# A change to a kernel

A Trainium2 kernel in Tile for eight cores. Each change is traced through the code before it is run; then its result is given, and at the end why.

## The inputs

From the reference program:

~~~python
D_MODEL = 1024
BATCH = 1
SEQ = 1024
DEPTH = 1
ML_H = 4
ML_HD = D_MODEL // 8
ML_W = ML_H * ML_HD
ML_CONV = 4
ML_CHUNK = 64
ATT_H = 8
ATT_KV = 2
ATT_HD = 64
ATT_W = ATT_H * ATT_HD
WINDOW = 128
ATT_BLOCK = WINDOW
ROPE_THETA = 10000.0
MIX_W = ML_W + ATT_W
IN_COLS = 4 * ML_W + 2 * ML_H + ATT_W + 2 * ATT_KV * ATT_HD
D_FF = 2816
FFN_CONV = 3
N_MOD = 6
RMS_EPS = 1e-6
kernel_name = "hybrid_mlstm_swa_convffn_layer"
_drawn_inputs = setup_float32
def setup_float32(seed: int = 0) -> dict:
    key = jax.random.key(0)
    ks = jax.random.split(key, 24)
    f32 = jnp.float32
    nrm = lambda k, shp, s: jax.random.normal(k, shp, f32) * s
    gain = lambda k, shp: 1.0 + 0.05 * jax.random.normal(k, shp, f32)
    L = DEPTH
    f_bias = jnp.linspace(3.0, 6.0, ML_H, dtype=f32)[None, :] + nrm(ks[7], (L, ML_H), 0.1)
    return {
        "x": nrm(ks[0], (BATCH, SEQ, D_MODEL), 1.0),
        "c": nrm(ks[1], (BATCH, D_MODEL), 1.0),
        "w_ada": nrm(ks[2], (L, D_MODEL, N_MOD * D_MODEL), 0.5 * D_MODEL ** -0.5),
        "b_ada": nrm(ks[3], (L, N_MOD * D_MODEL), 0.02),
        "pre_mix_g": gain(ks[4], (L, D_MODEL)),
        "w_in": nrm(ks[5], (L, D_MODEL, IN_COLS), D_MODEL ** -0.5),
        "ml_conv_w": nrm(ks[6], (L, ML_CONV, 2 * ML_W), ML_CONV ** -0.5),
        "ml_conv_b": nrm(ks[8], (L, 2 * ML_W), 0.02),
        "ml_i_b": nrm(ks[9], (L, ML_H), 0.1),
        "ml_f_b": f_bias,
        "ml_norm_g": gain(ks[10], (L, ML_H, ML_HD)),
        "attn_sinks": nrm(ks[11], (L, ATT_H), 1.0),
        "attn_norm_g": gain(ks[12], (L, ATT_W)),
        "w_out": nrm(ks[13], (L, MIX_W, D_MODEL), MIX_W ** -0.5),
        "post_mix_g": gain(ks[14], (L, D_MODEL)),
        "pre_ffn_g": gain(ks[15], (L, D_MODEL)),
        "w_up": nrm(ks[16], (L, D_MODEL, 2 * D_FF), D_MODEL ** -0.5),
        "ffn_conv_w": nrm(ks[17], (L, FFN_CONV, 2 * D_FF), FFN_CONV ** -0.5),
        "ffn_conv_b": nrm(ks[18], (L, 2 * D_FF), 0.02),
        "w_down": nrm(ks[19], (L, D_FF, D_MODEL), D_FF ** -0.5),
        "post_ffn_g": gain(ks[20], (L, D_MODEL)),
    }
def setup_float32(seed=0):
    import zlib
    import numpy as np
    out = dict(_drawn_inputs(seed))
    spreads = {}
    factors = {'pre_mix_g': 3.941,
     'ml_conv_b': 64.0,
     'ml_i_b': 200.0,
     'ml_norm_g': 7.908,
     'attn_sinks': 22.9,
     'attn_norm_g': 4.366,
     'post_mix_g': 4.058,
     'pre_ffn_g': 2.942,
     'ffn_conv_b': 7.449,
     'post_ffn_g': 4.208}
    for name, (base, spread) in spreads.items():
        noise = np.random.default_rng([zlib.crc32(name.encode()), seed]).standard_normal(out[name].shape)
        drawn = base * np.exp(spread * noise) if base else spread * noise
        out[name] = __import__('jax').numpy.asarray(drawn.astype(out[name].dtype))
    for name, factor in factors.items():
        out[name] = (out[name] * factor).astype(out[name].dtype)
    return out
def setup_inputs():
    return {k: jnp.asarray(v).astype(jnp.bfloat16) for k, v in setup_float32(0).items()}
~~~

## The kernel

This version passes the check below. Parts that the changes do not touch are left out, as marked.

~~~python
import math
import numpy as np
import ml_dtypes
import concourse.bass as bass
from concourse import mybir
from concourse.replica_groups import get_dma_mask_from_physical, logical_to_physical_core_id
BF = mybir.dt.bfloat16
F32 = mybir.dt.float32
I32 = mybir.dt.int32
ET = mybir.EngineType
OP = mybir.AluOpType
AF = mybir.ActivationFunctionType
AX = mybir.AxisListType
NEG = -1e30
EPS = 1e-6
LN_S = math.log(0.25 / math.sqrt(128.0))
def input_shard_spec():
    return {
        "w_down": (None, "hbm", None),
        "w_ada": (None, ("core_a", "core_b", "hbm"), None),
        "c": (None, ("core_a", "core_b", "hbm")),
    }
def _consts():
# ... lines 24 to 26 left out
    bfc[:, 0:128] = eye
    bfc[:, 128:256] = np.where(s[:, None] <= s[None, :], 0.0, NEG)
    kj = np.arange(256)[None, :]
    rel = s[:, None] + 128 - kj
# ... lines 31 to 39 left out
    for b in range(8):
        kt[b, :, 0:128] = eye
        kt[b, :, 148:276] = rope[128 * b:128 * b + 128]
        kt[b, :, 276:404] = rope[128 * b + 128:128 * b + 256]
        am = np.where(ok & (kj >= 128) if b == 0 else ok, 0.0, NEG).astype(ml_dtypes.bfloat16)
        kt[b, :, 404:532] = am.view(np.float32)
        pc = kt[b, :, 128:148]
        pc[:, 0] = 1.0 if b > 0 else 0.0
        pc[:, 1] = 1.0 if b % 2 == 0 else 0.0
        for j in range(8):
            pc[:, 2 + j] = 1.0 if 6 - j < b else 0.0
            pc[:, 10 + j] = 0.0 if 6 - j < b else NEG
    return kt.reshape(1024, 532), bfc.astype(ml_dtypes.bfloat16)
def _peer(arm, r):
    ph = logical_to_physical_core_id(arm.logical - arm.logical % 8 + r, 0)
    me = int(arm) % 128
    return dict(pid=ph % 8, routing_id=arm.pa.rid, dma_engine_mask=get_dma_mask_from_physical(me, ph))
def _from(arm, r):
    ph = logical_to_physical_core_id(arm.logical - arm.logical % 8 + r, 0)
    return bin(get_dma_mask_from_physical(ph, int(arm) % 128)).count("1")
def kernel(tc, ins, outs):
# ... lines 61 to 65 left out
    V, S, G, T = nc.vector, nc.scalar, nc.gpsimd, nc.tensor
    dep = mybir.DependencyInfo(mybir.DependencyClass.Sync, mybir.DependencyReason.DATA)
    def x2d(n):
        a = ins[n]
        return a.rearrange("o a b -> (o a) b")
    with tc.sbuf_pool(name="sb", bufs=1) as sb, tc.psum_pool(name="ps", bufs=1) as ps:
        def st(shape, dt, name, tag=None):
            return sb.tile(shape, dt, name=name, tag=tag or name)
        def pt(shape=(128, 512), dt=F32, tag="b", bufs=4, name="pb"):
            return ps.tile(list(shape), dt, name=name, tag=tag, bufs=bufs)
        def rsqrt(y, x, bias, scale=1.0):
            t = sb.tile([128, 4], F32, name="lt", tag="lt", bufs=2)[:, 0:x.shape[1]]
            S.activation(t, x, AF.Ln, bias=bias, scale=scale)
            S.activation(y, t, AF.Exp, scale=-0.5)
# ... lines 80 to 86 left out
        gath = st([128, 4, 7, 256], BF, "gath")
        warm = st([128, 512], BF, "warm")
        stf = stall[:].rearrange("p a b -> p (a b)").bitcast(F32)
        V.memset(halo1[:], 0.0)
        V.memset(halo2[:], 0.0)
        G.memset(stf[:, 1000:1862], 0.0)
        V.memset(stf[:, 0:1000], 0.0)
        V.memset(warm[:], 0.0)
        rows5 = [st([128, 128], BF, n) for n in ("ah", "al", "nMh", "nMl", "E2r")]
        for t_ in rows5:
# ... lines 97 to 102 left out
        epsc = st([128, 1], F32, "epsc")
        zr = st([4, 128], F32, "zr")
        lnS = st([128, 1], F32, "lnS")
        hxo = st([128, 8, 132], BF, "hxo")
# ... lines 107 to 110 left out
        V.memset(lnS[:], LN_S)
        V.memset(zr[:], 0.0)
        V.memset(hxo[:, :, 0:2], 0.0)
        V.memset(hxo[:, :, 130:132], 0.0)
# ... lines 115 to 120 left out
        def ld(t, src, eng=None):
            return (eng or nc.sync).dma_start(out=t, in_=src)
        with tc.manual_schedule(engines={ET.PE, ET.Activation, ET.DVE, ET.Pool, ET.SP}), \
             tc.collective(replica_groups=[list(range(8))],
# ... lines 125 to 127 left out
            A_ = nc.scalar
# ... lines 129 to 131 left out
            ld(wa1[:], wada[:, 0:2048])
            S.preload_act_table_set("natural_log_exp_and_others")
            ld(cvec[:], ins["c"].rearrange("o k -> k o"), A_)
            cb = st([128, 256], BF, "cb")
# ... lines 136 to 162 left out
            am = kt[:, 404:532].bitcast(BF)
            pc = kt[:, 128:148]
            bif = st([4, 2], BF, "bif")
            chain = []
            def bulk(t, src):
                d = ld(t, src)
                if len(chain) >= 3:
                    tc.add_manual_dep(d.ins, chain[-3].ins.name, dep, reason="pace")
                chain.append(d)
            wi = {"v": wi_v}
            def load_wi(nm, lo, n):
                t = st([128, 8, n], BF, "wi_" + nm)
                wi[nm] = t
                for i in range(n // 256):
                    bulk(t[:, :, i * 256:(i + 1) * 256], win[:, :, lo + i * 256:lo + (i + 1) * 256])
            def load_main():
                bulk(wi_v[:, 4:8, 0:256], win[:, 4:8, 1024:1280])
                bulk(wi_v[:, :, 256:512], win[:, :, 1280:1536])
                for d in chain:
                    tc.add_manual_dep(d.ins, m1mm.ins.name, dep, reason="pace")
                ld(kt[:, 0:148], d_kt[bass.ds(pid * 128, 128), 0:148])
                load_wi("k", 512, 512)
                ld(kt[:, 148:532], d_kt[bass.ds(pid * 128, 128), 148:532])
                load_wi("kv", 2568, 256)
                load_wi("a", 2056, 512)
                load_wi("q", 0, 512)
            def load_main2():
                load_wi("o", 1536, 512)
                n0 = len(chain)
                for i in range(2):
                    bulk(wa2[:, i * 2048:(i + 1) * 2048], wada[:, 2048 + i * 2048:4096 + i * 2048])
                for m in smc:
                    tc.add_manual_dep(chain[n0 - 1].ins, m.ins.name, dep, reason="pace")
                for i in (2, 3, 0, 1):
                    bulk(wo[:, 2 * i:2 * i + 2, :], wov[:, 2 * i:2 * i + 2, :])
            wa2 = st([128, 4096], BF, "wa2")
            wo = st([128, 8, 1024], BF, "wo")
            wov = x2d("w_out").rearrange("(k p) n -> p k n", p=128)
            wupv = x2d("w_up").rearrange("(k p) n -> p k n", p=128)
            wu = {}
            def load_wu(j, tag):
                n = 256 if j < 5 else 128
                t = st([128, 8, 2, n], BF, f"wu{j}", tag)
                wu[j] = t
                for gv in range(2):
                    bulk(t[:, :, gv, :], wupv[:, :, bass.ds(cc_ * 1408 + gv * 2816 + j * 256, n)])
            wd = {}
            wdv = x2d("w_down").rearrange("(k p) n -> p k n", p=128)
            def load_wd(j, tag):
                n = 4 if j < 2 else 3
                t = st([128, 4, 1024], BF, f"wd{j}", tag)
                wd[j] = t
                for i in range(0, n, 2):
                    m = min(n, i + 2)
                    bulk(t[:, i:m, :], wdv[:, 4 * j + i:4 * j + m, :])
            pw = pt(tag="y")
            def fill(t, n):
                for _ in range(n):
                    T.matmul(t, warm[:, 0:128], warm[:], start=True, stop=True)
            def warmup(n):
                fill(pw[:], n)
            warmup(5)
            ce = st([128, 1], F32, "ce")
            S.activation(ce[:], cvec[:], AF.Exp, scale=-1.0)
            V.tensor_scalar_add(ce[:], ce[:], 1.0)
            V.reciprocal(ce[:], ce[:])
            cact = st([128, 1], BF, "cact")
            V.tensor_tensor(cact[:], cvec[:], ce[:], OP.mult)
            pm = pt(tag="y")
            m1mm = None
            for j in range(16):
                mm = T.matmul(pm[:, j:j + 1], wa1[:, j * 128:(j + 1) * 128], cact[:], start=True, stop=True)
                m1mm = mm
            m1p = st([128, 16], F32, "m1p")
            V.tensor_copy(m1p[:], pm[:, 0:16])
            inc = cx.remote_dma_broadcast_einops(mod1[:], m1p[:], remote_sem=s_m1, repeat="R p f -> S p R f")
            load_main()
            ld(bif[:, 0:1], ins["ml_i_b"].rearrange("o h -> h o"), G)
            ld(bif[:, 1:2], ins["ml_f_b"].rearrange("o h -> h o"), G)
            ld(crC[0:8, :], rows("post_mix_g"), G)
            ld(crC[8:16, :], rows("pre_ffn_g"), G)
            ld(crC[16:24, :], rows("post_ffn_g"), G)
            cx.wait_inc(s_m1, inc, acquire=[mod1[:]])
            ssx = st([128, 2], F32, "ssx")
            rx = st([128, 2], F32, "rx")
            junk = st([128, 1024], BF, "junk")
            xso = st([128, 1024], BF, "xso", "S2c")
            xsh = st([128, 1024], BF, "xsh", "S2d")
            S.activation(junk[:], xo[:], AF.Square, accum_out=ssx[:, 1:2])
            rsqrt(rx[:, 1:2], ssx[:, 1:2], epsc[:], 1.0 / 1024)
            S.activation(junk[:], xh[:], AF.Square, accum_out=ssx[:, 0:1])
            pca = pt(dt=BF, shape=(128, 1024), tag="y")
            T.transpose(pca[:, 0:56], crA[:], ident[0:56, 0:56])
            cA = st([128, 56], F32, "cA")
            V.tensor_copy(cA[:], pca[:, 0:56])
            warmup(2)
            V.tensor_scalar_mul(xso[:], xo[:], rx[:, 1:2])
            rsqrt(rx[:, 0:1], ssx[:, 0:1], epsc[:], 1.0 / 1024)
            dq = st([128, 32, 128], BF, "dq", "S8")
            def build_dq(tiles, eng):
                for i in tiles:
                    for tap in range(4):
                        c_ = tap * 8 + i
                        if eng is G:
                            G.tensor_tensor(dq[:, c_, :], ident, ccol[:, c_:c_ + 1].to_broadcast([128, 128]), OP.mult)
                        else:
                            V.tensor_scalar_mul(dq[:, c_, :], ident, ccol[:, c_:c_ + 1])
            AB1 = st([128, 16], F32, "AB1")
            V.tensor_reduce(AB1[:], mod1[:].rearrange("p r f -> p f r"), AX.X, OP.add)
            V.tensor_tensor(AB1[:], AB1[:], cA[:, 8:24], OP.add)
            V.scalar_tensor_tensor(AB1[:, 8:16], AB1[:, 8:16], 1.0, cA[:, 0:8], OP.add, OP.mult)
            phs = []
            def x_t(xs_):
                for k4 in range(2):
                    ph = pt(dt=BF, shape=(128, 1024))
                    for kk in range(4):
                        k = 4 * k4 + kk
                        T.transpose(ph[:, kk * 128:(kk + 1) * 128], xs_[:, k * 128:(k + 1) * 128], ident)
                    phs.append(ph)
            x_t(xso)
            pcc = pt(dt=BF, shape=(128, 1024), tag="y")
            T.transpose(pcc[:, 0:48], crow[0:48, :], ident[0:48, 0:48])
            ccol = st([128, 48], F32, "ccol")
            V.tensor_copy(ccol[:], pcc[:, 0:48])
            hT = st([128, 8, 256], BF, "hT", "S4")
            def h_evac(own):
                for kk in range(4):
                    for k4 in range(2):
                        k = 4 * k4 + kk
                        dst = hT[:, k, own * 128:own * 128 + 128]
                        src = phs[(0 if own else 2) + k4][:, kk * 128:(kk + 1) * 128]
                        if k4 == 0:
                            V.tensor_scalar(dst, src, AB1[:, 8 + k:9 + k], AB1[:, k:k + 1], OP.mult, OP.add)
                        else:
                            S.activation(dst, src, AF.Identity, bias=AB1[:, k:k + 1], scale=AB1[:, 8 + k:9 + k])
            h_evac(1)
            build_dq((4, 5, 6, 7), G)
            V.tensor_scalar_mul(xsh[:], xh[:], rx[:, 0:1])
            pg = pt(tag="y")
            pv = pt(tag="y")
            def v_mm(n0, k):
                T.matmul(pv[:, n0 * 256:n0 * 256 + 256], hT[:, k, 128:256], wi["v"][:, k, n0 * 256:n0 * 256 + 256], start=k == 0, stop=k == 7)
            for k in (0, 4, 1, 5, 2, 6, 3, 7):
                T.matmul(pg[:, 0:8], hT[:, k, 128:256], wg[:, k, :], start=k == 0, stop=k == 7)
                v_mm(0, k)
            gsb = st([128, 8], F32, "gsb")
            V.tensor_copy(gsb[:], pg[:, 0:8])
            x_t(xsh)
            for k in range(8):
                v_mm(1, k)
            h_evac(0)
            pgT = pt(shape=(128, 4, 128), tag="y")
            for gi in (1, 0):
                T.transpose(pgT[0:4, gi, :], gsb[:, gi * 4:gi * 4 + 4], identf)
            bfc_ = st([4, 2], F32, "bfc")
            V.tensor_copy(bfc_[:], bif[:])
            row = lambda n: st([4, 128], F32, n)
            fr, fn, ir, ge, Fr, ar, Mr = (row(n) for n in ("fr", "fn", "ir", "ge", "Fr", "ar", "Mr"))
            V.tensor_scalar_add(fr[:], pgT[0:4, 1, :], bfc_[:, 1:2])
            V.scalar_tensor_tensor(fn[:], fr[:], -1.0, fr[:], OP.mult, OP.max)
            S.activation(ge[:], fn[:], AF.Exp, scale=-1.0)
            S.activation(ge[:], ge[:], AF.Ln, bias=1.0)
            V.scalar_tensor_tensor(fr[:], fr[:], 0.0, ge[:], OP.min, OP.subtract)
            V.tensor_tensor_scan(Fr[:], fr[:], zr[:], 0.0, OP.add, OP.add)
            V.tensor_scalar_add(ir[:], pgT[0:4, 0, :], bfc_[:, 0:1])
            V.tensor_tensor(ar[:], ir[:], Fr[:], OP.subtract)
            V.tensor_tensor_scan(Mr[:], ar[:], ar[:], NEG, OP.max, OP.max)
            S.preload_act_table_set("exp_and_others")
            qkT = st([128, 8, 128], BF, "qkT", "S2d")
            wie = st([128, 8, 132], BF, "pre")
            def qk_proj(base, jps=(0, 1)):
                for jp in jps:
                    pu = pt(shape=(128, 2, 256))
                    for jj in range(2):
                        qk_mm(base, jp, jj, pu)
                    qk_cp(base, jp, pu)
            def qk_mm(base, jp, jj, pu):
                j = 2 * jp + jj
                for k in range(8):
                    T.matmul(pu[:, jj, 0:131], wi["q" if base == 0 else "k"][:, k, j * 128:(j + 1) * 128], hT[:, k, 125:256], start=k == 0, stop=k == 7)
            def qk_cp(base, jp, pu):
                i = base + 2 * jp
                V.tensor_scalar_mul(wie[:, i:i + 2, 0:3], pu[:, :, 0:3], pc[:, 0:1])
                (S.copy if jp == (base == 0) else V.tensor_copy)(wie[:, i:i + 2, 3:131], pu[:, :, 3:131])
            def qk_conv(base, mm_only=False):
                pq_ = pt(shape=(128, 4, 128))
                for j in range(4):
                    i = base + j
                    T.matmul(pq_[:, j, :], crow[:], ident[:, 32 + i:33 + i].to_broadcast([128, 128]), start=True, stop=False)
                    for tap in range(4):
                        T.matmul(pq_[:, j, :], dq[:, tap * 8 + i, :], wie[:, i, tap:tap + 128], start=False, stop=tap == 3)
                if mm_only:
                    return pq_
                qk_silu(base, pq_)
            thq = []
            def qk_silu(base, pq_, both=True):
                th = sb.tile([128, 4, 128], F32, name="th", tag="rp1", bufs=1)
                S.activation(th[:], pq_[:], AF.Tanh, scale=0.5)
                if both:
                    V.scalar_tensor_tensor(qkT[:, base:base + 4, :], th[:], 1.0, pq_[:], OP.add, OP.mult)
                else:
                    thq.append(th)
            def gate_cols():
                pT_ = pt(tag="y")
                id4 = identf[0:4, 0:4]
                T.matmul(pT_[:, 12:16], Mr[:, 127:128].to_broadcast([4, 128]), id4, start=True, stop=True)
                T.matmul(pT_[:, 16:20], Fr[:, 127:128].to_broadcast([4, 128]), id4, start=True, stop=True)
                T.transpose(pT_[:, 0:4], ar[:], id4)
                T.transpose(pT_[:, 4:8], Mr[:], id4)
                T.transpose(pT_[:, 8:12], Fr[:], id4)
                return pT_
            qk_proj(4)
            S.copy(vaug[:, :, 0:128], pv[:].rearrange("p (h d) -> p h d", h=4))
            pq4 = qk_conv(4, True)
            pT_ = gate_cols()
            T.transpose(pT_[:, 256:512].bitcast(BF)[:, 0:24], crC[:], ident[0:24, 0:24])
            GC = st([128, 20], F32, "GC")
            V.tensor_copy(GC[:], pT_[:, 0:20])
            cC = st([128, 24], F32, "cC")
            acol, MF, AFt = GC[:, 0:4], GC[:, 4:12], GC[:, 12:20]
            wsb = st([128, 4], F32, "wsb")
            V.tensor_tensor(wsb[:], acol, AFt[:, 0:4], OP.subtract)
            S.activation(wsb[:], wsb[:], AF.Exp, bias=lnS[:])
            stm = st([128, 532], BF, "stm")
            V.tensor_copy(stm[:, 516:532].bitcast(F32), AFt)
            wv = st([128, 4, 129], BF, "wv")
            V.tensor_copy(ah, ar[:])
            V.tensor_tensor(al, ar[:], ah, OP.subtract)
            V.tensor_tensor(wv[:], vaug[:], wsb[:].unsqueeze(2).to_broadcast([128, 4, 129]), OP.mult)
            qk_silu(4, pq4)
            V.tensor_copy(cC[:], pT_[:, 256:512].bitcast(BF)[:, 0:24])
            pkv = pt(shape=(128, 2, 256))
            def kv_proj(i):
                for k in range(8):
                    T.matmul(pkv[:, i, :], hT[:, k, i * 128:(i + 1) * 128], wi["kv"][:, k, :], start=k == 0, stop=k == 7)
            kv_proj(0)
            kv_proj(1)
            S.copy(va[:, :, :, 0:64], pkv[:, :, 128:256].rearrange("p t (h d) -> p t h d", h=2))
            ktok = st([128, 512], BF, "ktok")
            pk = pt(dt=BF, shape=(128, 1024), tag="y")
            for h in range(4):
                T.transpose(pk[:, h * 128:(h + 1) * 128], qkT[:, 4 + h, :], ident)
            S.copy(ktok[:], pk[:, 0:512])
            def q_proj():
                pq = pt()
                for k in range(8):
                    T.matmul(pq[:, 0:256], hT[:, k, 128:256], wi["a"][:, k, len(pqs) * 256:(len(pqs) + 1) * 256], start=k == 0, stop=k == 7)
                pqs.append(pq)
# ... lines 411 to 413 left out
            for i in range(2):
                pC = pt(shape=(128, 2, 256), tag="y")
                for hh in range(2):
                    h = 2 * i + hh
                    T.matmul(pC[:, hh, 0:129], ktok[:, h * 128:(h + 1) * 128], wv[:, h, :], start=True, stop=True)
                smc.append(S.copy(stm[:, i * 258:(i + 1) * 258].rearrange("p (h d) -> p h d", h=2), pC[:, :, 0:129]))
            load_main2()
            frow = st([88, 128], BF, "frow")
            fcw = x2d("ffn_conv_w")
            def load_frow():
                for tap in range(3):
                    for gv in range(2):
                        i = (tap * 2 + gv) * 11
                        ld(frow[i:i + 11, :], fcw[tap:tap + 1, bass.ds(ccg * 1408 + gv * 2816, 1408)].rearrange("o (k p) -> (o k) p", p=128), G)
                for gv in range(2):
                    i = 66 + gv * 11
                    ld(frow[i:i + 11, :], ins["ffn_conv_b"][:, bass.ds(ccg * 1408 + gv * 2816, 1408)].rearrange("o (k p) -> (o k) p", p=128), G)
# ... lines 431 to 444 left out
            t1 = sb.tile([128, 2, 2, 64], F32, name="rp1", tag="rp1", bufs=1)
            t2 = sb.tile([128, 2, 2, 64], F32, name="rp2", tag="rp2", bufs=1)
# ... lines 447 to 452 left out
            for g in range(2):
# ... lines 454 to 456 left out
                t1 = sb.tile([128, 4, 64], F32, name="rq1", tag=f"rq1{g}", bufs=1)
                t2 = sb.tile([128, 4, 64], F32, name="rq2", tag=f"rq2{g}", bufs=1)
# ... lines 459 to 467 left out
            for i in range(2):
                T.transpose(ptk[:, i * 128:(i + 1) * 128], kr[:, i, :, :].rearrange("p g d -> p (g d)"), ident)
            S.copy(kaT[:], ptk[:, 0:256])
            psc = {}
            def masks():
                for p in range(2):
                    for g in range(2):
                        pb = pt(shape=(128, 2, 256), tag="y")
                        psc[p, g] = pb
                        T.matmul(pb[:], ident, am[:].unsqueeze(1).to_broadcast([128, 2, 256]), start=True, stop=False)
            masks()
            pu0 = pt(shape=(128, 2, 256))
            qk_mm(0, 0, 0, pu0)
            ptq = pt(dt=BF, shape=(128, 1024), tag="b")
            for i in range(4):
                T.transpose(ptq[:, i * 128:(i + 1) * 128], qr[:, i, :, :].rearrange("p g d -> p (g d)"), ident)
            qk_mm(0, 0, 1, pu0)
            S.copy(qaT[:], ptq[:, 0:512].rearrange("p (i t) -> p i t", i=4))
            nsk = st([128, 2, 4], F32, "nsk")
            V.tensor_scalar_mul(nsk[:], sink[:].rearrange("p (g i) -> p g i", g=2), -1.0)
            mx, nm, esk = (st([128, 2, 4], F32, n) for n in ("mx", "nm", "esk"))
            pr = st([128, 2, 4, 256], BF, "pr", "S4b")
            for (p, g), pb in psc.items():
                for ii in range(2):
                    T.matmul(pb[:, ii, :], qaT[64 * g:64 * g + 64, 2 * p + ii, :], kaT[64 * g:64 * g + 64, :], start=False, stop=ii == 1)
            qk_cp(0, 0, pu0)
            pu1 = pt(shape=(128, 2, 256))
            for jj in range(2):
                qk_mm(0, 1, jj, pu1)
            sAF = stall[:, :, 516:532].bitcast(F32).rearrange("p j f -> p f j")
            Ax = st([128, 4, 8], F32, "Ax")
            Mp = st([128, 4], F32, "Mp")
            flat = lambda t: t[:].rearrange("p h j -> p (h j)")
            for p in range(2):
                c2 = slice(2 * p, 2 * p + 2)
                for g in range(2):
                    V.reduce_max(mx[:, g, c2], psc[p, g][:], AX.X)
                    if (p, g) == (0, 1):
                        V.tensor_scalar_mul(wie[:, 2:4, 0:3], pu1[:, :, 0:3], pc[:, 0:1])
                    if (p, g) == (1, 1):
                        V.tensor_tensor(Sx[:, :, 0:7], sAF[:, 4:8, :], pc[:, 2:9].unsqueeze(1).to_broadcast([128, 4, 7]), OP.mult)
                    V.scalar_tensor_tensor(nm[:, g, c2], mx[:, g, c2], -0.125, nsk[:, g, c2], OP.mult, OP.min)
            V.tensor_tensor_scan(flat(Sc), flat(rst), flat(Sx), 0.0, OP.mult, OP.add)
            V.tensor_tensor(Ae[:, :, 0:7], sAF[:, 0:4, :], pc[:, 10:17].unsqueeze(1).to_broadcast([128, 4, 7]), OP.add)
            V.tensor_tensor(Ax[:], Ae[:], Sc[:], OP.add)
            V.reduce_max(Mp[:], Ax[:], AX.X)
            for p in range(2):
                for g in range(2):
                    for ii in range(2):
                        i = 2 * p + ii
                        S.activation(pr[:, g, i, :], psc[p, g][:, ii, :], AF.Exp, bias=nm[:, g, i:i + 1], scale=0.125)
                    if (p, g) == (0, 0):
                        S.copy(wie[:, 2:4, 3:131], pu1[:, :, 3:131])
            pm2 = pt()
            pq_ = qk_conv(0, True)
            pTs = st([128, 4, 2, 2, 128], BF, "pTs", "wi_kv")
            load_wu(0, None)
            load_wd(0, "wi_k")
            load_wu(1, None)
            load_wu(2, None)
            V.tensor_tensor(Ax[:], Ax[:], Mp[:].unsqueeze(2).to_broadcast([128, 4, 8]), OP.subtract)
            Axb = st([128, 4, 8], BF, "Axb")
            S.activation(Axb[:], Ax[:], AF.Exp)
            qs = {}
            def carry_i(j, eng):
                q_ = sb.tile([128, 4, 128], BF, name="qs", tag="qs", bufs=7)
                eng.tensor_tensor(q_[:], ident.unsqueeze(1).to_broadcast([128, 4, 128]), Axb[:, :, j:j + 1].to_broadcast([128, 4, 128]), OP.mult)
                qs[j] = q_
            def p_t(i, en):
                pp = pt(dt=BF, shape=(128, 1024), tag="y")
                for g in range(2):
                    for kb in range(2):
                        T.transpose(pp[:, (g * 2 + kb) * 128:(g * 2 + kb + 1) * 128], pr[:, g, i, kb * 128:(kb + 1) * 128], ident)
                if i == 1:
                    T.transpose(pp[:, 512:600], frow[:], ident[0:88, 0:88])
                (S.copy if en is S else V.tensor_copy)(pTs[:, i, :, :, :].rearrange("p g k t -> p (g k t)"), pp[:, 0:512])
                return pp
            for j in (0, 1):
                carry_i(j, G)
            p_t(0, V)
# ... lines 548 to 550 left out
            Mt = st([128, 4], F32, "Mt")
            V.tensor_tensor(Mt[:], MF[:, 0:4], Mp[:], OP.max)
            V.tensor_copy(fcol[:], pfr[:, 512:600])
            V.scalar_tensor_tensor(em2[:], MF[:, 4:8], -1.0, Mt[:], OP.mult, OP.subtract)
            V.tensor_scalar_min(em2[:], em2[:], 40.0)
            V.tensor_tensor(esk[:], nm[:], nsk[:], OP.subtract)
            qk_silu(0, pq_, False)
            po = pt()
            def o_mm(ks):
                for k in ks:
                    T.matmul(po[:], hT[:, k, 128:256], wi["o"][:, k, :], start=k == 0, stop=k == 7)
            o_mm(range(2))
            pE = pt(shape=(128, 4, 128))
            T.matmul(pE[0:4, 0, 0:1], Mp[:], identf[:, 0:1], start=True, stop=True)
            o_mm(range(2, 4))
            p_t(2, S)
# ... lines 567 to 569 left out
            Mtr = st([4, 128], F32, "Mtr")
            V.tensor_scalar_max(Mtr[:], Mr[:], Mpr[:, 0:1])
            V.tensor_scalar_mul(nMh, Mtr[:], -1.0)
            V.scalar_tensor_tensor(nMl, Mtr[:], -1.0, nMh, OP.mult, OP.subtract)
            S.activation(E2r, Mtr[:], AF.Exp, bias=Mpr[:, 0:1], scale=-1.0)
            V.scalar_tensor_tensor(qkT[:, 0:4, :], thq[0][:], 1.0, pq_[:], OP.add, OP.mult)
# ... lines 576 to 578 left out
            for j in range(32):
                T.matmul(pm2[:, j:j + 1], wa2[:, j * 128:(j + 1) * 128], cact[:], start=True, stop=True)
            m2p = st([128, 32], F32, "m2p")
            V.tensor_copy(m2p[:], pm2[:, 0:32])
# ... lines 583 to 593 left out
            DT = st([128, 4, 128], BF, "DT")
            pD = pt(shape=(128, 4, 128))
            sel = [ident[:, h:h + 1].to_broadcast([128, 128]) for h in range(4)]
            T.matmul(pD[:], ident, cmask.unsqueeze(1).to_broadcast([128, 4, 128]), start=True, stop=False)
            for h in range(4):
                for t_ in rows5[0:2]:
# ... lines 600 to 603 left out
            for h in range(4):
                T.matmul(pE[:, h, :], sel[h], rows5[4][:], start=True, stop=True)
            oat = st([128, 2, 4, 64], F32, "oat")
            rd = st([128, 2, 4], F32, "rd")
# ... lines 608 to 614 left out
            V.tensor_tensor(qE[:], qkT[:, 0:4, :], pE[:], OP.mult)
            G.tensor_scalar(em2[:], em2[:], EPS, 1e-36, OP.mult, OP.max)
            sg = st([128, 4, 128], BF, "sg")
            S.activation(sg[:], po[:].rearrange("p (h d) -> p h d", h=4), AF.Tanh, scale=0.5)
            S.preload_act_table_set("natural_log_exp_and_others")
            S.activation(DT[:], pD[:], AF.Exp, bias=lnS[:])
            ssa = st([128, 1], F32, "ssa")
# ... lines 622 to 628 left out
            for h in range(4):
                T.matmul(pS[:, h * 128:(h + 1) * 128], qkT[:, 4 + h, :], qkT[:, h, :], start=True, stop=True)
            sD = st([128, 4, 128], BF, "sD")
            cst = st([128, 4, 129], BF, "cst")
# ... lines 633 to 646 left out
            V.tensor_copy(cst[:, 0:2, :], pCs[0][:, :, 0:129])
            S.copy(cst[:, 2:4, :], pCs[1][:, :, 0:129])
            yb = [slice(0, 512), slice(512, 896), slice(896, 1024)]
            qs_ = [slice(256 * q, 256 * q + 256) for q in range(4)]
# ... lines 651 to 654 left out
            for h in range(4):
                T.matmul(pden[:, h:h + 1], sD[:, h, :], vaug[:, h, 128:129], start=True, stop=False)
                T.matmul(pden[:, h:h + 1], qE[:, h, :], cst[:, h, 128:129], start=False, stop=True)
            AB2 = st([128, 32], F32, "AB2")
            V.tensor_reduce(AB2[:], mod2[:].rearrange("p r f -> p f r"), AX.X, OP.add)
# ... lines 660 to 664 left out
            def out_mm(hf, js=range(4), qr_=range(4)):
                kq = [(hf * 4 + j, q) for j in js for q in qr_]
                for k, q in kq if hf else sorted(kq, key=lambda t: t[1]):
                    T.matmul(py[q][:], hcT[:, k, :], wo[:, k, qs_[q]], start=k == 4, stop=k == 3)
            for h in range(4):
# ... lines 670 to 676 left out
            V.scalar_tensor_tensor(d2[:], dn[:], EPS, dn[:], OP.mult, OP.mult)
            V.tensor_tensor(d2[:], d2[:], em2[:], OP.max)
            numS = st([128, 4, 128], BF, "numS")
            for h in range(4):
# ... lines 681 to 684 left out
            rsqrt(rm[:], d2[:], 0.0)
            S.copy(m2b[:], pc2[0:32, 0:128])
            V.tensor_tensor(numS[:, 2:4, :], pN[1][:, :, 0:128], sg[:, 2:4, :], OP.mult)
            for h in (0, 1, 2):
                V.tensor_scalar_mul(hcat[:, h, :], numS[:, h, :], rm[:, h:h + 1])
            for h in (3,):
                S.mul(hcat[:, h, :], numS[:, h, :], rm[:, h:h + 1])
            def gain_rows(gi, base, nb, cp):
                p_ = pt()
                for j in range(4):
                    r = base + nb * 4 + j
                    T.matmul(p_[:, j * 128:(j + 1) * 128], ident[0:32, r:r + 1].to_broadcast([32, 128]), m2b[:], start=True, stop=True)
                cp(G12[gi][:, nb * 512:(nb + 1) * 512], p_[:])
            G12 = [st([128, 1024], BF, f"G{i}") for i in range(2)]
            for jp, en in ((0, V), (1, S)):
                pth = pt(dt=BF, shape=(128, 1024))
                for j in range(2):
                    T.transpose(pth[:, j * 128:(j + 1) * 128], hcat[:, jp * 2 + j, :], ident)
                for j in range(2):
                    k = jp * 2 + j
                    (V.tensor_scalar_mul if en is V else S.mul)(hcT[:, k, :], pth[:, j * 128:(j + 1) * 128], ccol[:, 40 + k:41 + k])
            gain_rows(0, 0, 0, S.copy)
            gain_rows(0, 0, 1, V.tensor_copy)
            out_mm(0)
# ... lines 709 to 717 left out
            def sums(q, a, src, n):
                S.activation(junk[:, 0:src.shape[1]], src, AF.Square, accum_out=a[:, q:q + 1])
                if q == 0:
                    V.tensor_scalar(a[:, n:n + 1], a[:, 0:1], 1.0 / 1024, EPS, OP.mult, OP.add)
                elif q < n - 1:
                    V.scalar_tensor_tensor(a[:, n:n + 1], a[:, q:q + 1], 1.0 / 1024, a[:, n:n + 1], OP.mult, OP.add)
            def t_y(q):
                V.tensor_tensor(tt[:, qs_[q]], py[q][:], G12[0][:, qs_[q]], OP.mult)
            def t_dot(q, b):
                V.scalar_tensor_tensor(junk2[:], tt[:, qs_[q]], b, (xo if b == 2.0 else tt)[:, qs_[q]], OP.mult, OP.mult,
                                       accum_out=tx[:, int(b) - 1, q:q + 1])
            t_y(0)
# ... lines 730 to 743 left out
            V.reduce_sum(tx[:, 0, 0:1], sqp[:, 1, 0:128], AX.X)
            gain_rows(1, 24, 0, S.copy)
            V.tensor_reduce(tx2[:], tx[:], AX.X, OP.add)
            V.scalar_tensor_tensor(ss1[:], tx2[:, 0:1], ry[:], tx2[:, 1:2], OP.mult, OP.add)
# ... lines 748 to 750 left out
            dgx, dgt = (st([128, 128], BF, n) for n in ("dgx", "dgt"))
            S.preload_act_table_set("gelu_apprx_tanh_and_others")
            V.tensor_scalar_mul(dgx[:], ident, r1[:])
            V.tensor_scalar(dgt[:], ident, r1[:], ry[:], OP.mult, OP.mult)
            hlast = st([128, 8, 2], BF, "hlast")
            pf = pt()
            fill(pf[:], 13)
            def h2_evac(k, src, en):
                if en is S:
                    S.activation(hxo[:, k, 2:130], src, AF.Identity, bias=AB2[:, 8 + k:9 + k], scale=AB2[:, 16 + k:17 + k])
                else:
                    V.tensor_scalar(hxo[:, k, 2:130], src, AB2[:, 16 + k:17 + k], AB2[:, 8 + k:9 + k], OP.mult, OP.add)
            for k4 in range(4):
                ph = pt()
                for kk in range(2):
                    k = k4 * 2 + kk
                    ks = slice(k * 128, (k + 1) * 128)
                    T.matmul(ph[:, kk * 128:(kk + 1) * 128], xo[:, ks], dgx[:], start=True, stop=False)
                    T.matmul(ph[:, kk * 128:(kk + 1) * 128], tt[:, ks], dgt[:], start=False, stop=True)
                for kk in range(2):
                    h2_evac(k4 * 2 + kk, ph[:, kk * 128:(kk + 1) * 128], S if k4 % 2 else V)
            hl = V.tensor_copy(hlast[:], hxo[:, :, 128:130])
            def load_late():
                n0 = len(chain)
                load_wu(3, "wa2")
                load_wd(1, "wi_v")
                load_wu(4, "wi_a")
                load_wd(2, "wi_q")
                load_wu(5, "wi_kv")
                for d in chain[n0:n0 + 3]:
                    tc.add_manual_dep(d.ins, hl.ins.name, dep, reason="pace")
# ... lines 782 to 797 left out
            for arm in tc.SwitchCoreId([ET.Pool], n=128):
                me = arm.logical % 8
                nl = sum(_from(arm, r) for r in range(me + 1, 8))
                if nl:
                    cx.wait_inc(s_loc, nl, acquire_for_writing=[stm[:]], block_collective=True)
            aT = st([128, 2, 11, 128], BF, "aT", "wi_o")
            aTo, aTp = aT[:, 0], aT[:, 1]
            yq = [pt(tag="y") for _ in range(4)]
            def up_mm(ct, hx, pu, lo, hi):
                for gv in range(2):
                    for k in range(8):
                        T.matmul(pu[gv][:, gv, lo:hi], wu[ct // 2][:, k, gv, (ct % 2) * 128:(ct % 2) * 128 + 128], hx[:, k, lo:hi], start=k == 0, stop=k == 7)
            def act0(ct, pu):
                res = []
                for gv in range(2):
                    t0 = sb.tile([128, 128], F32, name="f0", tag="f0", bufs=6)
                    i = (4 + gv) * 11 + ct
                    S.activation(t0[:], pu[gv][:, gv, 2:130], AF.Identity, bias=fcol[:, 66 + gv * 11 + ct:67 + gv * 11 + ct], scale=fcol[:, i:i + 1])
                    res.append(t0)
                return res
            def conv(ct, pu, t0s):
                f = lambda tap, gv: fcol[:, (tap * 2 + gv) * 11 + ct:(tap * 2 + gv) * 11 + ct + 1]
                t1s, res = [], []
                def tap1(gv):
                    t1 = sb.tile([128, 128], F32, name="f1", tag="f1", bufs=4)
                    V.scalar_tensor_tensor(t1[:], pu[gv][:, gv, 1:129], f(1, gv), t0s[gv][:], OP.mult, OP.add)
                    t1s.append(t1)
                def tap0(gv):
                    t2 = sb.tile([128, 128], BF, name="f2", tag="f2", bufs=6)
                    V.scalar_tensor_tensor(t2[:], pu[gv][:, gv, 0:128], f(0, gv), t1s[gv][:], OP.mult, OP.add)
                    res.append(t2)
                for op, gv in ((tap1, 0), (tap0, 0), (tap1, 1), (tap0, 1)) if pu[0] is not pu[1] else ((tap1, 0), (tap1, 1), (tap0, 0), (tap0, 1)):
                    op(gv)
                return res
            def gate(ct, own, res, en=G):
                gg = sb.tile([128, 128], BF, name="gg", tag="gg", bufs=3)
                S.activation(gg[:], res[0][:], AF.Gelu_apprx_tanh)
                en.tensor_tensor((aTo if own else aTp)[:, ct, :], gg[:], res[1][:], OP.mult)
            def down(ct, own):
                a = aTo if own else aTp
                for nb in range(2):
                    n = 384 if own and nb else 512
                    T.matmul(yq[(0 if own else 2) + nb][:, 0:n], a[:, ct, :], wd[ct // 4][:, ct % 4, nb * 512:nb * 512 + n],
                             start=ct == 0, stop=ct == 10)
            V.scalar_tensor_tensor(hxp[:, :, 0:2], hlast[:], pc[:, 1:2], halo2[:], OP.mult, OP.add)
            V.tensor_copy(hxp[:, :, 130:132], halo1[:])
            NE = 2
            early = []
            for ct in range(NE):
                pu = pt(shape=(128, 2, 256))
                pu = [pu, pu]
                up_mm(ct, hxo, pu, 0, 130)
                early.append((ct, conv(ct, pu, act0(ct, pu))))
            V.tensor_copy(hxo[:, :, 0:2], halo1[:])
            waits = []
            pend, pendp = [], []
            for ct, r_ in early:
# ... lines 855 to 861 left out
                for w in waits:
                    gate(*w)
                waits = [(ct, True, r_), (ct, False, conv(ct, [pp, pp], t0p))]
                pend.append((ct, True))
                pendp.append((ct, False))
            KEEP, sent = 5, False
            order = []
            for ct in range(NE, 6):
                order += [(ct, False), (ct, True)]
            order += [(ct, False) for ct in range(6, 11)] + [(ct, True) for ct in range(6, 11)]
            for ct, own in order:
                last = (ct, own) == order[-1]
                pu = pt(shape=(128, 2, 256))
                pus = [pu, pt(shape=(128, 2, 256)) if last else pu]
                up_mm(ct, hxo if own else hxp, pus, 0, 130)
                t0s = act0(ct, pus)
                r_ = conv(ct, pus, t0s)
                for w in waits:
                    gate(*w)
                waits = [(ct, own, r_)]
                if len(pendp) > (0 if own and ct > 5 else 2):
                    down(*pendp.pop(0))
                elif len(pend) > (2 if ct < NE + 1 else KEEP):
                    down(*pend.pop(0))
                (pend if own else pendp).append((ct, own))
                if (ct, own) == (3, True):
                    for q in range(3):
                        V.scalar_tensor_tensor(x1[:, yb[q]], tt[:, yb[q]], ry[:], xo[:, yb[q]], OP.mult, OP.add)
                if own and ct > 5 and not pendp and not sent:
                    sent = True
                    yp = st([128, 1024], BF, "yp", "S2c")
                    V.tensor_copy(yp[:, 0:512], yq[2][:])
                    S.copy(yp[:, 512:1024], yq[3][:])
                    for arm in tc.SwitchCoreId([ET.Pool], n=128):
                        me = arm.logical % 8
                        cx.remote_dma(yr[:], yp[:], remote_sem=s_y, **_peer(arm, me ^ 1))
                        cx.wait_inc(s_y, _from(arm, me ^ 1), acquire=[yr[:]])
            gate(*waits[0], en=V)
            S.preload_act_table_set("natural_log_exp_and_others")
            yo = [yq[0], yq[1][:, 0:384], pt(tag="y", shape=(128, 128))]
            def down_q(ct, q):
                T.matmul(yo[q][:], aTo[:, ct, :], wd[ct // 4][:, ct % 4, yb[q]], start=ct == 0, stop=ct == 10)
# ... lines 904 to 925 left out
            for arm in tc.SwitchCoreId([ET.Pool], n=128):
                me = arm.logical % 8
                for q, s_ in enumerate(s_o):
                    if me:
                        cx.remote_dma(gath[:, q, me - 1, :], ob[:, qs_[q]], remote_sem=s_, **_peer(arm, 0))
                    else:
                        cx.wait_inc(s_, sum(_from(arm, r) for r in range(1, 8)), acquire=[gath[:, q, :, :]])
            with tc.If(pid == 0):
# ... lines 934 to 937 left out
~~~

## The check

Each version is built for the chip and then run in the instruction-level simulator with its race detector on. The run must end, and the outputs must be finite and agree with the reference within bounds. A version can fail by a data race, a semaphore race, a deadlock, NaN or inf, wrong values, a read of memory that it has not written, or a refusal by the build. The simulator fills memory that was never written with NaN and refuses most reads of bytes that still belong to an earlier tile. Tile gives a tile its slot at its first write; tiles of one tag take their slots in the order in which the code first writes them, while other ready work may be reordered; a deadlock over slots is found when the kernel is built.

## Change 1, to the kernel above

~~~diff
--- before.py
+++ after.py
@@ -216,9 +216,9 @@
                     m = min(n, i + 2)
                     bulk(t[:, i:m, :], wdv[:, 4 * j + i:4 * j + m, :])
             pw = pt(tag="y")
-            def fill(t, n):
+            def fill(t, n, w=512):
                 for _ in range(n):
-                    T.matmul(t, warm[:, 0:128], warm[:], start=True, stop=True)
+                    T.matmul(t[:, 0:w], warm[:, 0:128], warm[:, 0:w], start=True, stop=True)
             def warmup(n):
                 fill(pw[:], n)
             warmup(5)
@@ -255,7 +255,8 @@
             T.transpose(pca[:, 0:56], crA[:], ident[0:56, 0:56])
             cA = st([128, 56], F32, "cA")
             V.tensor_copy(cA[:], pca[:, 0:56])
-            warmup(2)
+            warmup(3)
+            fill(pw[:], 3, 128)
             V.tensor_scalar_mul(xso[:], xo[:], rx[:, 1:2])
             rsqrt(rx[:, 0:1], ssx[:, 0:1], epsc[:], 1.0 / 1024)
             dq = st([128, 32, 128], BF, "dq", "S8")
@@ -284,6 +285,7 @@
             T.transpose(pcc[:, 0:48], crow[0:48, :], ident[0:48, 0:48])
             ccol = st([128, 48], F32, "ccol")
             V.tensor_copy(ccol[:], pcc[:, 0:48])
+            fill(pw[:], 5, 128)
             hT = st([128, 8, 256], BF, "hT", "S4")
             def h_evac(own):
                 for kk in range(4):
@@ -323,11 +325,6 @@
             S.activation(ge[:], fn[:], AF.Exp, scale=-1.0)
             S.activation(ge[:], ge[:], AF.Ln, bias=1.0)
             V.scalar_tensor_tensor(fr[:], fr[:], 0.0, ge[:], OP.min, OP.subtract)
-            V.tensor_tensor_scan(Fr[:], fr[:], zr[:], 0.0, OP.add, OP.add)
-            V.tensor_scalar_add(ir[:], pgT[0:4, 0, :], bfc_[:, 0:1])
-            V.tensor_tensor(ar[:], ir[:], Fr[:], OP.subtract)
-            V.tensor_tensor_scan(Mr[:], ar[:], ar[:], NEG, OP.max, OP.max)
-            S.preload_act_table_set("exp_and_others")
             qkT = st([128, 8, 128], BF, "qkT", "S2d")
             wie = st([128, 8, 132], BF, "pre")
             def qk_proj(base, jps=(0, 1)):
@@ -342,8 +339,10 @@
                     T.matmul(pu[:, jj, 0:131], wi["q" if base == 0 else "k"][:, k, j * 128:(j + 1) * 128], hT[:, k, 125:256], start=k == 0, stop=k == 7)
             def qk_cp(base, jp, pu):
                 i = base + 2 * jp
-                V.tensor_scalar_mul(wie[:, i:i + 2, 0:3], pu[:, :, 0:3], pc[:, 0:1])
-                (S.copy if jp == (base == 0) else V.tensor_copy)(wie[:, i:i + 2, 3:131], pu[:, :, 3:131])
+                (S.copy if base or jp else V.tensor_copy)(wie[:, i:i + 2, 0:131], pu[:, :, 0:131])
+                mask3(i)
+            def mask3(i):
+                V.tensor_scalar_mul(wie[:, i:i + 2, 0:3], wie[:, i:i + 2, 0:3], pc[:, 0:1])
             def qk_conv(base, mm_only=False):
                 pq_ = pt(shape=(128, 4, 128))
                 for j in range(4):
@@ -371,7 +370,13 @@
                 T.transpose(pT_[:, 4:8], Mr[:], id4)
                 T.transpose(pT_[:, 8:12], Fr[:], id4)
                 return pT_
-            qk_proj(4)
+            qk_proj(4, (0,))
+            V.tensor_tensor_scan(Fr[:], fr[:], zr[:], 0.0, OP.add, OP.add)
+            qk_proj(4, (1,))
+            V.tensor_scalar_add(ir[:], pgT[0:4, 0, :], bfc_[:, 0:1])
+            V.tensor_tensor(ar[:], ir[:], Fr[:], OP.subtract)
+            V.tensor_tensor_scan(Mr[:], ar[:], ar[:], NEG, OP.max, OP.max)
+            S.preload_act_table_set("exp_and_others")
             S.copy(vaug[:, :, 0:128], pv[:].rearrange("p (h d) -> p h d", h=4))
             pq4 = qk_conv(4, True)
             pT_ = gate_cols()
@@ -502,7 +507,7 @@
                 c2 = slice(2 * p, 2 * p + 2)
                 for g in range(2):
                     V.reduce_max(mx[:, g, c2], psc[p, g][:], AX.X)
-                    if (p, g) == (0, 1):
+                    if (p, g) == (0, 0):
                         V.tensor_scalar_mul(wie[:, 2:4, 0:3], pu1[:, :, 0:3], pc[:, 0:1])
                     if (p, g) == (1, 1):
                         V.tensor_tensor(Sx[:, :, 0:7], sAF[:, 4:8, :], pc[:, 2:9].unsqueeze(1).to_broadcast([128, 4, 7]), OP.mult)
~~~

### Trace

1. The diff, hunk by hunk.
 a. `fill(t, n, w=512)` writes `t[:, 0:w]` from `warm[:, 0:w]`.
 b. `warmup(2)` becomes `warmup(3)` plus `fill(pw[:], 3, 128)`; this touches `pw` (PSUM tag "y").
 c. `fill(pw[:], 5, 128)` is added after the `ccol` copy, so `pw` is last written later than before.
 d. The `Fr`, `ir`, `ar`, `Mr` lines and the `exp_and_others` preload leave their place after `fr`.
 e. `qk_cp` copies columns 0:131 with one instruction, and the new `mask3` multiplies columns 0:3 of `wie` in place. The choice of engine changes.
 f. `qk_proj(4)` is split into `(0,)` and `(1,)`, with the moved lines placed between and after.
 g. The masked write from `pu1` moves from `(0, 1)` to `(0, 0)`.

2. Hunk a. The callers are `fill(pw[:], n)`, `fill(pf[:], 13)` and the new ones with 128. `pw` and `pf` come from `pt()`, shape (128, 512). With w=512 the slices are the old full operands. With w=128 the stationary operand is [128, 128], the moving operand [128, 128], the output 128 fp32 columns, or 512 bytes of one 2 KiB bank. `warm` is [128, 512] and `V.memset(warm[:], 0.0)` covers it before any fill. All matmuls carry `start=True, stop=True`, so nothing accumulates on stale data. Shapes agree.

3. Hunks b and c: does the longer life of `pw` starve tag "y", with 4 slots? First writes in order are `pw` 1, `pm` 2, `pca` 3, `pcc` 4, then `pg`, `pv`, `pgT`, `pT_`. The old last write of `pw` fell before `pcc`; the new one falls after the `pcc` transpose. All four tiles can therefore be live together, which is exactly four slots. The fifth, `pg`, is first written by `T.matmul(pg[:, 0:8], ...)`, after the five new fills on the same TensorE queue. `pm` was already read into `m1p`, `pca` into `cA`. No fill waits for `pg`, `pv` or anything after it, so no cycle forms.

4. Could a fill clear `has_written` bits of a live accumulation? The Trainium skill's PSUM page says that a first matmul clears the whole 2 KiB bank in the quadrants written. PSUM is padded to a bank per tile, and `pw` still holds its own bank until its last fill. No group is open in it: `pm` is complete, and `pcc` is a transpose in a different bank. `pg` and `pv` open later. `pw` is never read, so zeros there reach nothing.

5. Hunk d: who reads the moved tiles between the old and new places? Between them stand `qkT`, `wie` allocations, function definitions and `qk_proj`. `qk_mm` reads `wi["k"]` and `hT`; `qk_cp` and `mask3` read `pu`, `wie`, `pc`. None names `Fr`, `ir`, `ar` or `Mr`. Their first readers are `gate_cols`, on `Mr[:, 127:128]`, `Fr[:, 127:128]`, `ar`, `Mr`, `Fr`, called after `qk_conv(4, True)`, and later `V.tensor_copy(ah, ar[:])`. The new order is `fr`, Fr scan, ir, ar, Mr, then `gate_cols`, so every input is written first.

6. `pgT` now lives through the `ir` line, after both projections. The next "y" tile is `pT_`, eighth in the list; `pcc`, `pg` are free by then (`ccol` and `gsb` copied), and the `qk_proj` and `qk_conv` tiles use tag "b". Even if `pT_` waited on `pgT`, its reader `V.tensor_scalar_add(ir[:], ...)` precedes it in the code and does not need `pT_`. `pv` stays until `S.copy(vaug...)`, as it did. That possible cycle is ruled out.

7. The table preload. ScalarE now runs `ge` Exp, `ge` Ln, copy of pu(jp=0), copy of pu(jp=1), preload, copy of `vaug`. The Ln still comes before the switch. The Trainium skill's ScalarE page says copy is in every set, so copies under the earlier set are valid. The first later function is Tanh in `qk_silu(4, pq4)` or Exp for `wsb`, both after the preload; `exp_and_others` contains both.

8. Hunk e, engine selection by hand. Old: `jp == (base == 0)`; base 4, jp 0 gave S, jp 1 gave V; base 0, jp 0 gave V. New: `base or jp`; base 4 gives S both times; base 0, jp 0 gives V. `pu` is PSUM and `wie` is SBUF, legal for both engines.

9. Widths. `qk_mm` writes `pu[:, jj, 0:131]` for jj 0 and 1, so the copy of `pu[:, :, 0:131]` reads only written columns. `wie` rows have 132 columns; the conv reads `tap:tap + 128`, at most 3:131, so column 131 stays unread. For i = 4, 6 and 0 the rows are 4:6, 6:8 and 0:2; rows 2:4 come from the `pu1` code.

10. Can `mask3` run before the copy it modifies, or the conv before `mask3`? The copy on S and `mask3` on V overlap in `wie[:, i:i+2, 0:3]`; Tile tracks that overlap as read-after-write and makes the semaphore. For i = 0 both are on V: the Trainium skill warns that a same-engine read-after-write needs a semaphore, and Tile's dependency covers same-engine pairs too. The conv on TensorE reads columns 0:3 and is ordered after `mask3` likewise.

11. Is the in-place multiply safe in a two-port mode? The skill's warning concerns partial overlap where one port overwrites what the other has yet to read. Here source and destination are the identical pattern [128, 2, 3], so each element is read and written at its own address. `pc[:, 0:1]` is 1.0 or 0.0, so rounding to bf16 before the multiply gives the same values as after. The inputs are finite products, so 0 times them is 0.

12. Hunk f, queue cycle. VectorE's new order is `fr`, mask3(4), Fr scan, mask3(6), ir, ar, Mr. mask3(4) waits for S's copy, which waits for `qk_mm` on TensorE. TensorE needs `hT`, `wi["k"]` and "b" slots held by `phs`, emptied by `h_evac(1)` and `h_evac(0)`, all earlier. S reaches its copy after `ge` Ln, which needs `fn`, earlier on V. TensorE meets `gate_cols` only after `qk_conv`, which needs `wie` and `dq` but not Mr. No queue waits backward. The first write of `wie` changes from V to S, but keeps its place in code order, and none of the moved lines has its tag "pre".

13. Hunk g. At `(0, 0)` V now waits for the `pu1` matmuls after one reduce. Those matmuls stand on TensorE before the loop, in tag "b"; the reduces read `psc`, tag "y". `pu1` needs a "b" slot released by `pu0` (`qk_cp(0, 0, pu0)`, earlier on V), `ptq` or older projection tiles, none released by this loop in printed lines. The write to columns 0:3 and the S copy to 3:131 are disjoint, and their reads of one `pu1` bank are serialised by Tile. It still precedes `qk_conv(0, True)`.

14. Weighing. No semaphore, remote DMA or SBUF tile is added. The riskiest access is `mask3` rewriting `wie[:, i:i + 2, 0:3]` after a copy on another engine; the tracked overlap with that copy and with the conv closes it. The longer `pw` closes on the TensorE order before `pg`. The left-out lines leave a small remainder. A pass is expected.

Verdict before the run: it passes the check (chance of passing: 92 in 100).

### Result

The version passed the check.

## Why change 1 passed

A near version read memory that it had not written, or went out of bounds:

~~~text
concourse.bass_interp.WorkerFailure: Worker process crashed during simulation: 1 (exit code 1), 2 (exit code 1), 3 (exit code 1), 4 (exit code 1), 5 (exit code 1), 6 (exit code 1), 7 (exit code 1), 8 (exit code 1)
Worker 1 raised RuntimeError: Attempt to read data for sbuf tensor pre_374 (id: 74) accessed memory that's uninitialized
(The other workers' errors are in this exception's `raised`, and on stderr.)
~~~

From that version to this one:

~~~diff
--- before.py
+++ after.py
@@ -508,6 +508,7 @@
                 for g in range(2):
                     V.reduce_max(mx[:, g, c2], psc[p, g][:], AX.X)
+                    if (p, g) == (0, 0):
+                        V.tensor_scalar_mul(wie[:, 2:4, 0:3], pu1[:, :, 0:3], pc[:, 0:1])
                     if (p, g) == (1, 1):
-                        mask3(2)
                         V.tensor_tensor(Sx[:, :, 0:7], sAF[:, 4:8, :], pc[:, 2:9].unsqueeze(1).to_broadcast([128, 4, 7]), OP.mult)
                     V.scalar_tensor_tensor(nm[:, g, c2], mx[:, g, c2], -0.125, nsk[:, g, c2], OP.mult, OP.min)
@@ -522,5 +523,5 @@
                         S.activation(pr[:, g, i, :], psc[p, g][:, ii, :], AF.Exp, bias=nm[:, g, i:i + 1], scale=0.125)
                     if (p, g) == (0, 0):
-                        S.copy(wie[:, 2:4, 0:131], pu1[:, :, 0:131])
+                        S.copy(wie[:, 2:4, 3:131], pu1[:, :, 3:131])
             pm2 = pt()
             pq_ = qk_conv(0, True)
~~~

The easiest place to break was the halo of `wie` rows 2:4. For base 0, jp 1 the code does not call `qk_cp`: it writes columns 0:3 inside the reduce loop and columns 3:131 in the later `S.copy`. The passing version keeps `V.tensor_scalar_mul(wie[:, 2:4, 0:3], pu1[:, :, 0:3], pc[:, 0:1])`, which reads the matmul output in `pu1`, already written by the two `qk_mm(0, 1, jj, pu1)` calls. It needs nothing from `wie`.

The near version instead called `mask3(2)` in the reduce loop, which reads `wie[:, 2:4, 0:3]` in place, while the only writer of those bytes, `S.copy(wie[:, 2:4, 0:131], ...)`, stood in a later loop. Dependencies follow code order, so nothing made the mask wait for that copy. The message says tensor `pre_374` was read uninitialized; `wie` is created with "pre" as both its name and its tag. The message names no instruction, but among the lines that differ only `mask3(2)` reads bytes of `wie` before they are written, and without it the version passes.

The in-place form is sound at rows 0:2, 4:6 and 6:8, because `qk_cp` issues the copy before `mask3(i)` and Tile's tracked read-after-write orders them. The moved scans and preload also precede `gate_cols` and the later Tanh and Exp.

On a chip. No chip run of this version is shown, and a pass in the simulator leaves that open.

The trace in hindsight. The forecast was right. Steps 9, 10 and 13 decided it: rows 4:6, 6:8 and 0:2 are copied before being masked, and rows 2:4 are written from `pu1` in disjoint ranges. The riskiest kind of access, `mask3` after its copy, was named correctly; the split write for rows 2:4 was covered by step 13.

Step 6's count of `pT_` as eighth agrees with the list of first writes in step 3: `pw`, `pm`, `pca`, `pcc`, `pg`, `pv`, `pgT`, `pT_`.

Step 14 left a small remainder to the left-out lines; the passing run settles that doubt for the simulator.

To carry over. When a masked PSUM-to-SBUF write is changed into a copy followed by an in-place mask, check at every call site that the copy comes before the mask in code order, especially where copy and mask are placed by hand in separate loops.
